# A change to a kernel

A Trainium2 kernel in raw Bass. Each change is traced through the code before it is run; then its result is given, and at the end why.

## The inputs

From the reference program:

~~~python
D_MODEL = 1024
BATCH = 1
SEQ = 128
DEPTH = 2
DEC_BATCH = 1
DEC_SEQ = 256
PAST_LEN = 128
GRID_W = 64
POOL_WIDTH = D_MODEL // 4
POOL_WINDOWS = (2, 4, 8, 16)
POOL_GROUPS = len(POOL_WINDOWS)
POOL_GC = POOL_WIDTH // POOL_GROUPS
ATTN_HEADS = 4
HEAD_DIM = 64
V_DIM = 2 * HEAD_DIM
ATTN_WIDTH = ATTN_HEADS * V_DIM
QK_WIDTH = ATTN_HEADS * 2 * HEAD_DIM
CONV_WIDTH = D_MODEL - POOL_WIDTH - ATTN_WIDTH
CONV_K = 31
MIX_WIDTH = POOL_WIDTH + ATTN_WIDTH + CONV_WIDTH
IN_WIDTH = POOL_WIDTH + 2 * QK_WIDTH + ATTN_WIDTH + 2 * CONV_WIDTH
AXIS_DIM = HEAD_DIM // 2
ROPE_THETA = 10000.0
N_GROUPS = 4
EXPERTS_PER_GROUP = 8
N_EXPERTS = N_GROUPS * EXPERTS_PER_GROUP
TOP_K = 2
EXPERT_FF = D_MODEL // 4
ALPHA = (2 * DEPTH) ** 0.25
BETA = (8 * DEPTH) ** -0.25
LN_EPS = 1e-5
Q_BLOCK = 128
kernel_name = "hybrid_pool_diffattn_conformer_hmoe_step"
~~~

The reference program's inputs, by name, type and shape:

~~~text
x_prompt: float32 [1, 128, 1024]
x_sample: float32 [1, 256, 1024]
cache_k: float32 [1, 2, 128, 4, 2, 64]
cache_v: float32 [1, 2, 128, 4, 128]
c: float32 [1, 1024]
c_ctx: float32 [1024]
w_mod: float32 [2, 1024, 6144]
b_mod: float32 [2, 6144]
w_in: float32 [2, 1024, 2304]
w_out: float32 [2, 1024, 1024]
pool_w: float32 [2, 4, 64, 64]
pool_scale: float32 [2, 256]
diff_lambda: float32 [2, 4, 64]
subln_g: float32 [2, 128]
conv_dw: float32 [2, 31, 256]
conv_ln_g: float32 [2, 256]
conv_ln_b: float32 [2, 256]
conv_pw: float32 [2, 256, 256]
ln1_g: float32 [2, 1024]
ln1_b: float32 [2, 1024]
ln2_g: float32 [2, 1024]
ln2_b: float32 [2, 1024]
router_grp: float32 [2, 1024, 4]
router_grp_b: float32 [2, 4]
router_exp: float32 [2, 1024, 32]
router_exp_b: float32 [2, 32]
w_gate: float32 [2, 32, 1024, 256]
w_up: float32 [2, 32, 1024, 256]
w_down: float32 [2, 32, 256, 1024]
~~~

## The kernel

This version passes the check below. Parts that the changes do not touch are left out, as marked.

~~~python
from contextlib import ExitStack
import math
import numpy as np
import concourse.bass as bass
from concourse import mybir
F32 = mybir.dt.float32
I32 = mybir.dt.int32
ALU = mybir.AluOpType
ACT = mybir.ActivationFunctionType
AX = mybir.AxisListType.X
ds = bass.ds
P = 128
D = 1024
# ... lines 14 to 17 left out
T = SEQ + LAT
NT = T // P
KD = D // P
GRID_W = 64
POOL = D // 4
# ... lines 23 to 27 left out
CONV = D - POOL - AW
TAPS = 31
AXIS = HD // 2
NG = 4
EPG = 8
NE = NG * EPG
FF = D // 4
ALPHA = (2 * DEPTH) ** 0.25
EPS = 1e-5
PAIRS = 2 * T
ST = PAIRS // P
W = 64
RING = 4
SLOT_COLS = 768
HALF = SLOT_COLS // 2
SLOT = KD * SLOT_COLS
NMOD = 6 * KD
MOD_STEPS = 6 * D // (2 * SLOT_COLS)
STEP_TILES = 2 * SLOT_COLS // P
GROUP_TILES = STEP_TILES // 4
USES = (4, 3, 3, 2)
MAIN_ROUNDS = NE // RING
# ... lines 50 to 56 stand in the diff
POOL_COLS = 2 * PP + SEQ + 2 * PP + LAT
POOL_LAT = 3 * PP + SEQ
POOL_N = POOL_COLS - 2 * PP
CP = TAPS // 2
GLU_COLS = 4 * CP + T
GLU_LAT = 3 * CP + SEQ
CONV_N = GLU_COLS - 2 * CP
CONV_LAT = 2 * CP + SEQ
VECS = [("b_mod", NMOD), ("pool_scale", POOL // P), ("subln_g", 1), ("conv_ln_g", CONV // P),
        ("conv_ln_b", CONV // P), ("ln1_g", KD), ("ln1_b", KD), ("ln2_g", KD), ("ln2_b", KD)]
VCOL, NVEC = {}, 0
for _name, _n in VECS:
    VCOL[_name] = NVEC
    NVEC += _n
CONST_COLS = [("ident", P), ("ones", P), ("rot", P), ("cos", LAT), ("sin", LAT),
              ("rank", NE), ("turns", MAX_TURNS), ("inv", 2 * POOL_N), ("tri", P), ("place", P),
              ("chunk", CHUNKS), ("sixty_fours", STEPS_64), ("tok", 2 * NT), ("tok_rank", 2 * NT), ("row", 1)]
def shape_constants():
    c = {}
    c["ident"] = np.eye(P)
# ... lines 77 to 79 left out
    half = AXIS // 2
    for j in range(P):
        if (j // half) % 2 == 0:
            rot[j + half, j] = -1.0
        else:
            rot[j - half, j] = 1.0
# ... lines 86 to 90 left out
    ang = coord[(p // AXIS) % 2, :] * inv[p % half][:, None]
# ... lines 92 to 95 left out
    c["chunk"] = np.tile(np.arange(CHUNKS), (P, 1))
# ... lines 97 to 101 left out
    c["turns"] = np.tile(np.arange(MAX_TURNS) * 2, (P, 1))
# ... lines 103 to 109 left out
    table = np.concatenate([c[n].reshape(P, k) for n, k in CONST_COLS], axis=1).astype(np.float32)
    lam = np.array([0.8 - 0.6 * math.exp(-0.3 * l) for l in range(DEPTH)])
    lam = np.stack([lam, 1.0 - lam], axis=-1)[:, None, :].repeat(P, axis=1).astype(np.float32)
    return table, lam
class Signal:
    def __init__(self, sem, per_layer, step=1, credit=0):
        self.sem, self.per_layer, self.step, self.credit = sem, per_layer, step, credit
    def at(self, l, n):
        return (l * self.per_layer + n) * self.step + self.credit
class Steps:
# ... lines 120 to 125 left out
    def check(self):
        assert self.n == self.raised.per_layer, (self.raised.sem, self.n, self.raised.per_layer)
DVE_STEPS = 191
def build(nc, g, consts, lam_dram, u_rows, y_pairs, y_prompt, y_sample, new_k, new_v):
    with ExitStack() as ctx:
        def sb(name, shape, dt=F32):
            return ctx.enter_context(nc.sbuf_tensor(name, shape, dt))
        def signal(name, per_layer, step=1, credit=0):
            return Signal(ctx.enter_context(nc.semaphore(name)), per_layer, step, credit)
        ring = sb("ring", [P, RING, SLOT])
# ... lines 136 to 138 left out
        XS = 6912
        arena = sb("arena", [P, 2 * XS])
        pool_sums = sb("pool_sums", [P, 4 * POOL_COLS])
# ... lines 142 to 158 left out
        extra_tab = sb("extra_tab", [1, LISTED], I32)
        turns_tab = sb("turns_tab", [1, DEPTH], I32)
        row_idx = sb("row_idx", [P, 2 * CHUNKS], I32)
        extra_idx = sb("extra_idx", [P, 2, 2], I32)
        C, at = {}, 0
        for name, n in CONST_COLS:
            C[name] = cst[:, at:at + n]
            at += n
        ident = C["ident"]
        def place(base, *sizes):
            out, at = [], base
            for n in sizes:
                out.append(arena[:, at:at + n])
                at += n
            return out, at
        (mixT, qT, kT, ckT), end = place(0, KD * T, HEADS * T, HEADS * T, HEADS * PAST)
        assert end <= XS
        (vrow, cv, ck_rows, apad, glu, cacc, probs, dw_rows), end = place(
            XS, NT * AW, AW, QK, 2 * POOL_COLS, 2 * GLU_COLS, 2 * CONV_N, 4 * T, CONV)
        assert end <= 2 * XS
# ... lines 179 to 186 left out
        csil = arena[:, XS + NT * AW + AW + QK + 2 * POOL_COLS:][:, 0:2 * T].rearrange("p (c n) -> p c n", c=2)
# ... lines 188 to 191 left out
        aT = uflat[:, 0:2 * T].rearrange("p (b k q) -> p b k q", b=2, k=NT)
        orow = uflat[:, 2 * T:2 * T + NT * AW].rearrange("p (t h e) -> p t h e", t=NT, h=HEADS)
        crow = uflat[:, 2 * T + NT * AW:2 * T + NT * AW + NT * CONV].rearrange("p (t n) -> p t n", t=NT)
        sumX = pool_sums[:, 0:2 * POOL_COLS].rearrange("p (c n) -> p c n", c=2)
        sumY = pool_sums[:, 2 * POOL_COLS:4 * POOL_COLS].rearrange("p (c n) -> p c n", c=2)
        mrow = arena[:, 0:2 * HALF].rearrange("p (b n) -> p b n", b=2)
        yk = arena[:, 0:NT * 2 * D].rearrange("p (t n) -> p t n", t=NT)
        urow = arena[:, XS:XS + NT * D].rearrange("p (t n) -> p t n", t=NT)
        ysum = urow
        hot = arena[:, XS + NT * D:XS + NT * D + 2 * NT * P].rearrange("p (i n) -> p i n", i=2 * NT)
        at_ = XS + NT * D + 2 * NT * P
        codes = arena[:, at_:at_ + 4 * NT * CHUNKS].rearrange("p (i n) -> p i n", i=2 * NT)
        at_ += 4 * NT * CHUNKS
# ... lines 205 to 211 stand in the diff
        hrow = arena[:, NT * 2 * D + FF:NT * 2 * D + 2 * FF].rearrange("p (b n) -> p b n", b=2)
        assert NT * 2 * D + 2 * FF <= XS and 2 * W == P and FF == 2 * P
        hT = krow[:, 0:FF].rearrange("p (b n) -> p b n", b=2)
        tri = C["tri"]
        ln_t = arena[:, XS + NT * AW:XS + NT * AW + (2 + KD) * T].rearrange("p (b n) -> p b n", b=2 + KD)
        xrow = arena[:, 0:NT * D].rearrange("p (t n) -> p t n", t=NT)
        at = [0]
        def rts(*shape):
            n = int(np.prod(shape))
            v = arena[:, at[0]:at[0] + n]
            at[0] += n
            return v if len(shape) == 1 else v.rearrange("p (a b) -> p a b", a=shape[0])
        lg = rts(NT, NG + NE)
        og = rts(NT, NG)
        gtmp = rts(NT, NG)
        o12 = rts(2 * NT, NE)
        o1, o2 = o12[:, 0:NT], o12[:, NT:]
        etmp, asg = rts(NT, NE), rts(NT, NE)
        prod = rts(2 * NT, NE)
        over = rts(NE, STEPS_64)
        over6 = rts(2 * NT, STEPS_64)
        ce, cb = rts(NE), rts(NE + 1)
        code_big = rts(2 * CHUNKS)
        upto = rts(LISTED, NE)
        r3 = sb("r3", [P, 12, NT])
        gmax, gsum, gw, m1, m2, cm, q, w1, w2, rq, gcm, _ = [r3[:, i, :] for i in range(12)]
        r6 = sb("r6", [P, 6, 2 * NT])
        c12, e12, r12, j12, p12, b12 = [r6[:, i, :] for i in range(6)]
# ... lines 240 to 246 stand in the diff
        bstat = sb("bstat", [P, NT, 6])
        cstat = sb("cstat", [P, NT, 4])
        rms = sb("rms", [P, 2, NT * HEADS])
        ps = ctx.enter_context(nc.psum_tensor("ps", [P, 8, 512], F32))
        s_cst = signal("const_loaded", 0, 16)
        s_xin = signal("x_rows_loaded", 0, 16)
        s_cin = signal("cond_loaded", 0, 16)
        s_xt = signal("x_turned", 0)
        s_ctl = signal("tables_zeroed", 0)
        s_crow = signal("cond_rows_silu", 0)
        s_cT = signal("cond_transposed", 0)
        s_sT = signal("cond_ready", 0)
        s_zero = signal("zeros_written", 0)
        vec_loaded = signal("vec_loaded", len(VECS) + 2, 16)
        vec_ready = signal("vec_transposed", 1, credit=1)
# ... lines 262 to 265 left out
        lam_ready = signal("lambda_ready", 1, credit=1)
# ... lines 267 to 271 left out
        slot_done = [signal(f"slot_done{s}", USES[s], credit=1) for s in range(RING)]
        slot_loaded = [signal(f"slot_loaded{s}", USES[s], 32) for s in range(RING)]
        glu_cols_loaded = signal("glu_columns_loaded", 1, 16)
        exp_loaded = [signal(f"expert_loaded{s}", 0, 16) for s in range(RING)]
# ... lines 276 to 330 left out
        u2_act = signal("u2_act", KD // 2)
        u2_dve = signal("u2_dve", KD // 2)
        logits_ready = signal("logits_ready", 1)
        urow_turned = signal("urow_turned", 6)
        urow_ready = signal("urow_ready", 6)
        gdiff = signal("group_diff", 1)
        gexp = signal("group_exp", 1)
        ediff = signal("expert_diff", 1)
        eexp = signal("expert_exp", 1)
        assign_ready = signal("assignment", 1)
        ranks_ready = signal("ranks", 1)
        codes_ready = signal("chunk_codes", 1)
        code_sums = signal("code_sums", 1)
# ... lines 344 to 351 stand in the diff
        h_ready = signal("h_rows_ready", 0, credit=2)
        h_turned = signal("h_turned", 0, credit=2)
# ... lines 354 to 361 stand in the diff
        out_k = signal("new_kv_stored", 2, 16)
        kv_free = signal("kv_rows_free", 1, credit=1)
        out_turned = signal("out_turned", 0)
        out_rows = signal("out_rows", 0)
        s_out = signal("y_stored", 0, 16)
        dve_self = signal("dve_step", DVE_STEPS)
        def engine_wait(eng):
            def wait(sig, l, n, alone=False):
                eng.wait_ge(sig.sem, sig.at(l, n))
                if alone:
                    eng.nop(nofuse=True)
            return wait
        def rounds_before(eng, l):
            turns = eng.value_load(turns_tab[0:1, 0:1], min_val=1, max_val=MAX_TURNS) if l else 0
            full = l * MAIN_ROUNDS
            return full, turns, lambda s: full + turns if s < 2 else full
# ... lines 378 to 381 left out
        slot = [ring[:, s, :].rearrange("p (k n) -> p k n", k=KD) for s in range(RING)]
        gate_w = [ring[:, s, 0:KD * FF].rearrange("p (k f) -> p k f", k=KD) for s in range(RING)]
        up_w = [ring[:, s, KD * FF:2 * KD * FF].rearrange("p (k f) -> p k f", k=KD) for s in range(RING)]
        gate_up_w = [ring[:, s, 0:2 * KD * FF].rearrange("p (j k f) -> p j k f", j=2, k=KD) for s in range(RING)]
        down_w = [ring[:, s, 2 * KD * FF:3 * KD * FF].rearrange("p (k n) -> p k n", k=2) for s in range(RING)]
# ... lines 387 to 397 left out
        def _(sp):
# ... lines 399 to 402 left out
            for l in range(DEPTH):
                before, turns_before, slot_before = rounds_before(sp, l)
                def load_slot(s, use, parts, first=None):
                    sp.wait_ge(slot_done[s].sem, slot_before(s) + l * USES[s] + (use + 1))
                    sp.nop(nofuse=True)
                    for i, (dst, src) in enumerate(parts):
                        sp.dma_start(dst, src).then_inc((first if first and i == 0 else slot_loaded[s]).sem, 16)
# ... lines 410 to 420 left out
                load_slot(0, 1, [(slot[0][:, :, POOL:SLOT_COLS], cols(w_in, c0, c0 + 2 * CONV, 0, KD)),
                                 (slot[0][:, 0:h2, 0:POOL], cols(w_in, 0, POOL, 0, h2)),
                                 (slot[0][:, h2:KD, 0:POOL], cols(w_in, 0, POOL, h2, KD))], first=glu_cols_loaded)
# ... lines 424 to 432 left out
                sp.dma_start(tail_w, cols(w_out, SLOT_COLS, D, 0, KD)).then_inc(tail_loaded.sem, 16)
                load_mod(2)
                load_mod(3)
                def load_experts(n, expert, used):
                    for i in range(n):
                        e = expert(i)
                        sp.wait_ge(slot_done[i].sem, used(i) + l * USES[i] + (USES[i] + 1))
                        sp.nop(nofuse=True)
                        sp.dma_start(gate_w[i], g["w_gate"][l:l + 1, ds(e, 1)].rearrange(
                            "o a (p k) f -> p (o a k) f", k=KD)).then_inc(exp_loaded[i].sem, 16)
                        sp.dma_start(up_w[i], g["w_up"][l:l + 1, ds(e, 1)].rearrange(
                            "o a (p k) f -> p (o a k) f", k=KD)).then_inc(exp_loaded[i].sem, 16)
                        sp.dma_start(down_w[i], g["w_down"][l:l + 1, ds(e, 1)].rearrange(
                            "o a (k p) n -> p (o a k) n", p=P)).then_inc(exp_loaded[i].sem, 16)
                with sp.Fori(0, MAIN_ROUNDS) as r:
                    load_experts(RING, lambda i: r * RING + i, lambda i: slot_before(i) + r)
                wait(chunks_ready, l, 1, alone=True)
                turns = turns_now(sp, l)
                with sp.Fori(0, turns) as r:
                    load_experts(2, lambda i: sp.value_load(extra_tab[0:1, ds(r * 2 + i, 1)], min_val=0, max_val=NE - 1),
                                 lambda i: slot_before(i) + MAIN_ROUNDS + r)
        @block.gpsimd
# ... lines 455 to 467 stand in the diff
                wait(vec_ready, l, 0, alone=True)
                for name, n in VECS:
                    pool.dma_start(vec_rows[VCOL[name]:VCOL[name] + n, :], row(name, n)).then_inc(vec_loaded.sem, 16)
                wait(lam_ready, l, 0, alone=True)
                pool.dma_start(lam_in[:], g["diff_lambda"][l:l + 1]).then_inc(vec_loaded.sem, 16)
                pool.dma_start(lam_c[:], lam_dram[l:l + 1].rearrange("o p c -> (o p) c")).then_inc(vec_loaded.sem, 16)
                wait(layer_x, l, KD, alone=True)
                pool.dma_start(dw_rows[0:TAPS, :], g["conv_dw"][l:l + 1].rearrange("o k n -> (o k) n")).then_inc(taps_loaded.sem, 16)
                pool.dma_start(ck_rows, g["cache_k"][0, l:l + 1].rearrange("o t h m d -> (o t) (h m d)")).then_inc(mix_loaded.sem, 16)
                pool.dma_start(cv, g["cache_v"][0, l:l + 1].rearrange("o t h e -> (o t) (h e)")).then_inc(mix_loaded.sem, 16)
                pool.dma_start(conv_pw[:], g["conv_pw"][l:l + 1].rearrange("o (k p) n -> p (o k) n", p=P)).then_inc(mix_loaded.sem, 16)
                for b in range(4):
# ... lines 480 to 483 left out
                    "o (k p) n -> p (o k) n", p=P)).then_inc(rt_loaded.sem, 16)
                pool.dma_start(router_w[:, :, NG:], g["router_exp"][l:l + 1].rearrange(
                    "o (k p) n -> p (o k) n", p=P)).then_inc(rt_loaded.sem, 16)
                pool.dma_start(router_b[0:NG, :], g["router_grp_b"][l:l + 1].rearrange("o n -> n o")).then_inc(rt_loaded.sem, 16)
                pool.dma_start(router_b[NG:, :], g["router_exp_b"][l:l + 1].rearrange("o n -> n o")).then_inc(rt_loaded.sem, 16)
                wait(ck_copied, l, 2, alone=True)
                pool.dma_start(new_k[0, l:l + 1].rearrange("o t h m d -> (o t) (h m d)"), krow[:]).then_inc(out_k.sem, 16)
                wait(proj_act, l, 13, alone=True)
                pool.dma_start(new_v[0, l:l + 1].rearrange("o t h e -> (o t) (h e)"), vrow[:, 0, :]).then_inc(out_k.sem, 16)
                for t in range(NT):
                    wait(urow_ready, l, 2 * t + 2, alone=True)
                    pool.dma_start(u_rows.rearrange("(t q h) n -> t q (h n)", t=NT, h=2)[t], urow[:, t, :]).then_inc(u_stored.sem, 16)
# ... lines 496 to 541 stand in the diff
                pool.dma_start(dst, xrow[:, t, :]).then_inc(s_out.sem, 16)
            pool.wait_ge(s_out.sem, 16 * NT)
        @block.tensor
        def _(pe):
            wait = engine_wait(pe)
            mm, tr = nc.tensor.matmul, nc.tensor.transpose
            pe.wait_ge(s_cst.sem, 16)
            pe.wait_ge(s_xin.sem, 32)
            for m in range(KD):
                for t in range(NT):
                    last = tr(ps[:, m, t * P:(t + 1) * P], xrow[:, t, m * P:(m + 1) * P], ident)
                last.then_inc(s_xt.sem, 1)
            pe.wait_ge(s_crow.sem, 1)
            pe.wait_ge(layer_x.sem, 1)
            for v in range(2):
                last = tr(ps[:, 0, 8 * v:8 * v + 8], krow[0:8, 256 + v * P:256 + (v + 1) * P], ident[0:8, 0:8])
# ... lines 558 to 561 left out
            for l in range(DEPTH):
                before, turns_before, slot_before = rounds_before(pe, l)
                def vectors():
                    wait(vec_loaded, l, len(VECS) + 2)
                    tr(ps[:, 6, 0:NVEC], vec_rows[:], ident[0:NVEC, 0:NVEC]).then_inc(vec_ready.sem, 1)
                def mod_product(j, bank, ks):
                    sa, sb_ = MOD_SLOTS[j]
                    if ks[0] == 0:
                        for s, use in zip(MOD_SLOTS[j], MOD_USE[j]):
                            pe.wait_ge(slot_loaded[s].sem, l * (32 * USES[s]) + 32 * (use + 1))
                    for k in ks:
                        both = sT[:, 2 * k:2 * k + 32]
                        for g_ in range(4):
# ... lines 575 to 578 left out
                            if k == KD - 1:
                                last.then_inc((slot_done[s] if g_ % 2 else mod_rows).sem, 1)
                def mod_turn(j, bank):
                    wait(mod_rows_copied, l, j + 1)
                    for i in range(GROUP_TILES):
                        last = tr(ps[:, bank, i * P:(i + 1) * P], mrow[:, j % 2, i * P:(i + 1) * P], ident)
# ... lines 585 to 620 left out
                for c in range(2):
                    last = tr(ps[:, 5, 32 * c:32 * c + TAPS], dw_rows[0:TAPS, c * P:(c + 1) * P], ident[0:TAPS, 0:TAPS])
                last.then_inc(dw_ready.sem, 1)
                pe.wait_ge(slot_loaded[0].sem, l * (32 * USES[0]) + 64)
# ... lines 625 to 627 left out
                project(5, 0, P, sig=slot_done[0])
                pe.wait_ge(slot_loaded[1].sem, l * (32 * USES[1]) + 64)
                for n in range(8):
                    if n == 6:
                        pe.wait_ge(slot_loaded[2].sem, l * (32 * USES[2]) + 64)
                    project(6 + n, 1 + n // 6, (n % 6) * P, sig=slot_done[1] if n == 5 else proj_ready)
                    if n >= 1:
                        rotate(n - 1)
                for t in range(NT):
                    project(14 + t, 2, 2 * P, rows=t, sig=slot_done[2] if t == NT - 1 else proj_ready)
# ... lines 638 to 643 left out
                for h in range(HEADS):
                    last = tr(ps[:, 2, h * P:(h + 1) * P], ck_rows[:, h * P:(h + 1) * P], ident)
                last.then_inc(ck_turned.sem, 1)
                wait(proj_act, l, 14)
                for h in range(HEADS):
                    last = tr(ps[:, 3, h * P:(h + 1) * P], kT[:, h, 0:SEQ], ident)
                last.then_inc(ck_turned.sem, 1)
                wait(conv_done, l, 1)
                for t in range(NT):
# ... lines 653 to 655 left out
                    for c in range(2):
                        last = tr(ps[:, 6 + t // 2, (t % 2) * CONV + c * P:(t % 2) * CONV + (c + 1) * P],
                                  cacc[:, c, a:a + P], ident)
# ... lines 659 to 675 left out
                def turn(u):
# ... lines 677 to 679 left out
                    for k in range(1 if u % NT == 0 else NT):
                        last = tr(ps[:, 4 + u % 2, k * P:(k + 1) * P], probs[:, u % 2, 0, k * P:(k + 1) * P], ident)
# ... lines 682 to 701 left out
                def conv_back():
                    wait(scores_used, l, NU)
                    for c in range(2):
                        for t in range(NT):
                            last = tr(ps[:, 2 + c, t * P:(t + 1) * P], crow[:, t, c * P:(c + 1) * P], ident)
# ... lines 707 to 726 left out
                for h in range(HEADS):
                    wait(o_normed, l, h + 1)
                    for t in range(NT):
                        last = tr(ps[:, (6 + h) % 8, t * P:(t + 1) * P], orow[:, t, h, :], ident)
# ... lines 731 to 746 left out
                pe.wait_ge(slot_loaded[3].sem, l * (32 * USES[3]) + 64)
                wait(tail_loaded, l, 1)
                for m in range(KD):
# ... lines 750 to 756 left out
                    last.then_inc({5: slot_done[3], 7: tail_used}.get(m, y1_ready).sem, 1)
# ... lines 758 to 766 left out
                for t in range(NT):
                    last = tr(ps[:, 5, t * (NG + NE):(t + 1) * (NG + NE)], lgT[:, t * P:(t + 1) * P],
                              ident[0:NG + NE, 0:NG + NE])
                last.then_inc(logits_ready.sem, 1)
                for n in range(6):
                    t, h = n // 2, n % 2
                    if n >= 4:
                        wait(urow_ready, l, n - 3)
                    for m in range(4):
                        last = tr(ps[:, n % 4, m * P:(m + 1) * P], uT[:, 4 * h + m, t * P:(t + 1) * P], ident)
                    last.then_inc(urow_turned.sem, 1)
                wait(assign_ready, l, 1)
                mm(ps[:, 7, 0:NT * NE], tri, asg_flat, start=True, stop=False, skip_group_check=True)
                for n in range(NT, 0, -1):
                    last = mm(ps[:, 7, (NT + 1 - n) * NE:(NT + 1) * NE], C["ones"], asg_flat[:, 0:n * NE], start=False,
                              stop=(n == 1), skip_group_check=True)
                last.then_inc(ranks_ready.sem, 1)
                wait(codes_ready, l, 1)
                for i in range(2 * NT):
                    last = mm(ps[:, 7, 0:2 * CHUNKS], hot[:, i, :], codes[:, i, :], start=(i == 0), stop=(i == 2 * NT - 1))
# ... lines 787 to 797 stand in the diff
                    pe.wait_ge(xc_ready.sem, done + (i + 3))
                    pe.wait_ge(h_ready.sem, done + (i + 1))
                    for k in range(KD):
                        for half in range(2):
                            last = mm(ps[W * half:W * (half + 1), i % 2, 0:2 * P].rearrange("p (j f) -> p j f", j=2),
                                      xc[:, i % 2, k, :], gate_up_w[s][:, :, k, half * P:(half + 1) * P],
                                      start=(k == 0), stop=(k == KD - 1), tile_position=(0, W * half))
                    last.then_inc(gu_ready.sem, 1)
                def turn_h(done, i):
                    pe.wait_ge(h_ready.sem, done + (i + 3))
                    pe.wait_ge(hT_ready.sem, done + (i + 1))
                    tr(ps[:, 2 + 5 * (i % 2), 0:P], hrow[:, i % 2, :], ident).then_inc(h_turned.sem, 1)
                def down(done, i, s):
                    pe.wait_ge(hT_ready.sem, done + (i + 3))
                    pe.wait_ge(y_rows.sem, done + (i + 1))
                    for f in range(2):
                        for half in range(2):
                            last = mm(ps[W * half:W * (half + 1), 3 + i % 2, :], hT[:, i % 2, f * W:(f + 1) * W],
                                      down_w[s][:, f, half * 512:(half + 1) * 512],
# ... lines 817 to 849 stand in the diff
                        wait(z_ready, l, KD + m - 3)
                    for t in range(NT):
                        last = tr(ps[:, m % 4, t * P:(t + 1) * P], ysum[:, t, m * P:(m + 1) * P], ident)
                    last.then_inc(y2_ready.sem, 1)
                    if m >= 1:
                        layer_norm(1, m - 1)
                layer_norm(1, KD - 1)
            wait(layer_x, DEPTH, KD)
            for n in range(2 * NT):
                t, h = n // 2, n % 2
                for m in range(4):
                    last = tr(ps[:, n, m * P:(m + 1) * P], xT[:, 4 * h + m, t * P:(t + 1) * P], ident)
                last.then_inc(out_turned.sem, 1)
        @block.scalar
        def _(act):
# ... lines 865 to 875 left out
            for l in range(DEPTH):
                before, turns_before, slot_before = rounds_before(act, l)
# ... lines 878 to 881 left out
                def mod_rows_out(j, bank):
                    wait(mod_rows, l, 2 * j + 2)
                    for s, use in zip(MOD_SLOTS[j], MOD_USE[j]):
                        act.wait_ge(slot_done[s].sem, slot_before(s) + l * USES[s] + (use + 1 + 1))
# ... lines 886 to 896 left out
                def proj_wait(n):
                    if n == 5:
                        act.wait_ge(slot_done[0].sem, slot_before(0) + l * USES[0] + (2 + 1))
                    elif n == 11:
                        act.wait_ge(slot_done[1].sem, slot_before(1) + l * USES[1] + (2 + 1))
                    elif n == 16:
                        act.wait_ge(slot_done[2].sem, slot_before(2) + l * USES[2] + (2 + 1))
# ... lines 904 to 919 left out
                wait(kv_free, l, 0)
# ... lines 921 to 980 left out
                def squares_root(which):
# ... lines 982 to 985 left out
                    fn(ln_t[:, 1, :], ps[:, 5, 0:T], ACT.Sqrt, bias=epsc[:], scale=1.0 / D).then_inc(root_ready.sem, 1)
# ... lines 987 to 997 left out
                fn(lgT, ps[0:NG + NE, 6, 0:T], ID, bias=router_b[:]).then_inc(logits_copied.sem, 1)
                wait(gdiff, l, 1)
                fn(gtmp, gtmp, ACT.Exp).then_inc(gexp.sem, 1)
                wait(out_k, l, 2)
                for n in range(6):
                    t, h = n // 2, n % 2
                    wait(urow_turned, l, n + 1)
                    dst = urow[:, t, :].rearrange("q (k p) -> q p k", k=KD)[:, h * 64:(h + 1) * 64, :]
                    fn(dst, ps[:, n % 4, :].rearrange("q (p k) -> q p k", k=KD), ID).then_inc(urow_ready.sem, 1)
                wait(ediff, l, 1)
                fn(q, q, ACT.Exp).then_inc(eexp.sem, 1)
                def silu(done, i):
# ... lines 1010 to 1030 stand in the diff
                    at_done = before * RING + NE + (turns_before + r) * 2
# ... lines 1032 to 1040 stand in the diff
                squares_root(1)
                for m in range(KD):
                    wait(normed, l, KD + m + 1)
                    fn(xT[:, m, :], uT[:, m, :], ID, bias=vcol("ln2_b", m), scale=vcol("ln2_g", m)).then_inc(layer_x.sem, 1)
            for n in range(2 * NT):
                t, h = n // 2, n % 2
                act.wait_ge(out_turned.sem, n + 1)
                fn(xrow[:, t, 512 * h:512 * h + 512], ps[:, n, :], ID).then_inc(out_rows.sem, 1)
        @block.vector
        def _(dve):
            wait = engine_wait(dve)
            v = nc.vector
            v.memset(sT[:, 2 * KD:], 0.0).then_inc(s_ctl.sem, 1)
            v.memset(epsc[:], EPS).then_inc(s_ctl.sem, 1)
            dve.wait_ge(s_ctl.sem, 2)
            for l in range(DEPTH):
                before, turns_before, slot_before = rounds_before(dve, l)
# ... lines 1058 to 1066 left out
                v.memset(arena[:, XS + NT * AW + AW + QK:XS + NT * AW + AW + QK + 2 * (POOL_COLS + GLU_COLS)],
# ... lines 1068 to 1215 left out
                def residual_norm(which):
                    o = which * KD
                    wait(mod_done, l, 2)
                    for m in range(KD):
# ... lines 1220 to 1222 left out
                        elif m == 5:
                            dve.wait_ge(slot_done[3].sem, slot_before(3) + l * USES[3] + (2 + 1))
# ... lines 1225 to 1234 left out
                    for m in range(KD):
                        v.scalar_tensor_tensor(uT[:, m, :], ps[:, 4, 0:T], -1.0 / D, uT[:, m, :], ALU.mult, ALU.add).then_inc(centred.sem, 1)
# ... lines 1237 to 1302 left out
                step(v.tensor_tensor(own_chunk, bn(C["chunk"], SIX, CHUNKS), bl(b12, SIX, CHUNKS), ALU.is_equal))
                own.add(v.tensor_tensor(codes[:, :, 0:CHUNKS], own_chunk, bl(C["tok"], SIX, CHUNKS), ALU.mult))
                v.tensor_tensor(codes[:, :, CHUNKS:], own_chunk, bl(C["tok_rank"], SIX, CHUNKS), ALU.mult).then_inc(codes_ready.sem, 1)
                nextra = cb[0:1, NE:NE + 1]
                own.add(v.tensor_tensor(upto[0:1], cb[0:1, 0:NE].unsqueeze(1).to_broadcast([1, LISTED, NE]),
                                        C["chunk"][0:1, 0:LISTED].unsqueeze(2).to_broadcast([1, LISTED, NE]), ALU.is_le))
                step(v.tensor_scalar(rnd[:, 0:MAX_TURNS], C["turns"][0:1], nextra, None, ALU.is_lt))
                own.add(v.tensor_reduce(extras_f[:], upto[0:1], AX, ALU.add))
                step(v.tensor_reduce(rnd[:, MAX_TURNS:], rnd[:, 0:MAX_TURNS], AX, ALU.add))
                wait(code_sums, l, 1)
                step(v.tensor_scalar(code_big, ps[:, 7, 0:2 * CHUNKS], 0.0, 100000.0, ALU.is_equal, ALU.mult))
                step(v.scalar_tensor_tensor(code_big, ps[:, 7, 0:2 * CHUNKS], 2.0, code_big, ALU.mult, ALU.add))
                v.tensor_scalar(row_idx[:], code_big, C["row"], None, ALU.add).then_inc(idx_ready.sem, 1)
                own.add(v.tensor_scalar(extra_tab[:], extras_f[:], -1.0, None, ALU.add))
                v.tensor_scalar(turns_tab[:, l:l + 1], rnd[:, MAX_TURNS:], 1.0, None, ALU.max).then_inc(chunks_ready.sem, 1)
                wait(gexp, l, 1)
                step(v.tensor_reduce(gsum, gtmp, AX, ALU.add))
                step(v.reciprocal(gw, gsum))
                wait(eexp, l, 1)
                step(v.tensor_scalar(rq, q, 1.0, None, ALU.add))
                step(v.reciprocal(cm, rq))
                step(v.tensor_tensor(w1, gw, cm, ALU.mult))
                step(v.tensor_tensor(w2, w1, q, ALU.mult))
                def copy_x(done, i):
                    dve.wait_ge(x_turned.sem, done + (i + 3))
                    dve.wait_ge(gu_ready.sem, done + (i + 1))
                    v.tensor_copy(xc[:, i % 2].rearrange("p (h j) n -> p j h n", h=2),
                                  ps[:, 5 + i % 2, :].rearrange("p (j h n) -> p j h n", j=4, h=2)).then_inc(xc_ready.sem, 1)
                def hidden(done, i):
                    dve.wait_ge(silu_ready.sem, done + (i + 1))
                    dve.wait_ge(h_turned.sem, done + (i + 1))
                    v.tensor_tensor(hrow[:, i % 2, :], sg[:, i % 2, :], ps[:, i % 2, P:2 * P], ALU.mult).then_inc(h_ready.sem, 1)
                def columns(done, i):
                    dve.wait_ge(h_turned.sem, done + (i + 3))
                    v.tensor_copy(hT[:, i % 2, :], ps[:, 2 + 5 * (i % 2), 0:P]).then_inc(hT_ready.sem, 1)
                def chunk(done, i, ahead, follow):
                    columns(done, i)
                    if ahead:
                        copy_x(done, i + 2)
                    if follow:
                        hidden(done, i + 1)
                done = before * RING + turns_before * 2
# ... lines 1345 to 1347 left out
                with dve.Fori(0, MAIN_ROUNDS - 1) as r:
                    for i in range(RING):
                        chunk(done + r * RING, i, True, True)
                for i in range(RING):
                    chunk(done + (NE - RING), i, i + 2 < RING, i + 1 < RING)
                wait(chunks_ready, l, 1)
                turns = turns_now(dve, l)
                with dve.Fori(0, turns) as r:
                    at_done = before * RING + NE + (turns_before + r) * 2
                    for i in range(2):
                        copy_x(at_done, i)
                    hidden(at_done, 0)
                    for i in range(2):
                        chunk(at_done, i, False, i == 0)
                for t in range(NT):
                    wait(y_loaded[t], l, 1)
                    step(v.tensor_scalar(ysum[:, t, :], yk[:, t, D:2 * D], w2[:, t:t + 1], None, ALU.mult))
                    v.scalar_tensor_tensor(ysum[:, t, :], yk[:, t, 0:D], w1[:, t:t + 1], ysum[:, t, :], ALU.mult, ALU.add).then_inc(y_sum.sem, 1)
# ... lines 1366 to 1370 left out
_OUTPUTS = [(1, SEQ, D), (1, LAT, D), (1, DEPTH, SEQ, HEADS, 2, HD), (1, DEPTH, SEQ, HEADS, VD)]
def kernel(**inputs):
# ... lines 1373 to 1386 left out
    u_rows = nc.dram_tensor("u_rows", (2 * T, D // 2), F32, kind="Internal").ap()
    y_pairs = nc.dram_tensor("y_pairs", (4 * T, D // 2), F32, kind="Internal").ap()
    build(nc, aps, aps["consts"], aps["lam"], u_rows, y_pairs, *outs)
    r = run(nc, [arrays], core_ids=[0])
    return tuple(r.results[0][f"out_{i}"] for i in range(len(_OUTPUTS)))
~~~

## The check

Each version is built for the chip and then run in the instruction-level simulator with its race detector on. The run must end, and the outputs must be finite and agree with the reference within bounds. A version can fail by a data race, a semaphore race, a deadlock, NaN or inf, wrong values, a read of memory that it has not written, or a refusal by the build. The simulator fills memory that was never written with NaN and refuses most reads of bytes that still belong to an earlier tile. The race detector takes semaphore waits and drains, with what follows from them, as order. Queue order serves between TensorE's matmuls and transposes, except in the row-tile case below; on another engine it does not order a compute instruction's write after an earlier compute instruction's read, whatever the distance. It also counts as data races, when nothing orders them, two engines on one PSUM bank and 32-partition quadrant, reads included; two matmuls from different row tiles of one tiling mode into one bank and quadrant; and two Pool instructions in which different Q7 cores both read or both write the same 16 partitions, the cores being counted from each operand's start partition. A wait on an engine's compute instruction covers its earlier compute instructions. Most reads of SBUF or PSUM bytes last written under another tensor's name are refused, padding included.

## Change 1, to the kernel above

~~~diff
--- before.py
+++ after.py
@@ -50,7 +50,8 @@
 MAX_EXTRAS = PAIRS // (W + 1)
 MAX_TURNS = -(-MAX_EXTRAS // 2)
 LISTED = 2 * MAX_TURNS
-CHUNKS = NE + LISTED
+CHUNKS = NE + LISTED + 2
+XBUFS = 4
 STEPS_64 = -(-T // W) - 1
 BIG = 1e30
 PP = 8
@@ -205,7 +206,7 @@
         own_chunk = arena[:, at_:at_ + 2 * NT * CHUNKS].rearrange("p (i n) -> p i n", i=2 * NT)
         at_ += 2 * NT * CHUNKS
         assert at_ <= 2 * XS
-        xg = pool_sums[:, 0:D].rearrange("p (b n) -> p b n", b=2)
+        xg = arena[:, NT * 2 * D - XBUFS * D // 2:NT * 2 * D].rearrange("p (b n) -> p b n", b=XBUFS)
         xc = tail[:, 0:2 * KD * W].rearrange("p (b k n) -> p b k n", b=2, k=KD)
         yrow = tail[:, 2 * KD * W:2 * KD * W + D].rearrange("p (b n) -> p b n", b=2)
         sg = arena[:, NT * 2 * D:NT * 2 * D + FF].rearrange("p (b n) -> p b n", b=2)
@@ -240,7 +241,7 @@
         c1, c2 = c12[:, 0:NT], c12[:, NT:]
         asg_flat = asg.rearrange("p t n -> p (t n)")
         lgT = arena[0:NG + NE, at[0]:at[0] + T]
-        assert at[0] + T <= NT * 2 * D
+        assert at[0] + T <= NT * 2 * D - XBUFS * D // 2
         small = sb("small", [P, 2, 2, 4])
         rnd = sb("rnd", [1, MAX_TURNS + 1])
         extras_f = sb("extras_f", [1, LISTED])
@@ -344,8 +345,8 @@
         idx_ready = signal("row_indices", 1)
         chunks_ready = signal("extra_list", 1)
         u_stored = signal("u_rows_stored", NT, 16)
-        xg_loaded = [signal(f"chunk_x_rows{b}", 0, 16) for b in range(2)]
-        x_turned = signal("chunk_x_turned", 0, credit=2)
+        xg_loaded = [signal(f"chunk_x_rows{b}", 0, 16) for b in range(XBUFS)]
+        x_turned = signal("chunk_x_turned", 0, credit=XBUFS)
         xc_ready = signal("chunk_x_copied", 0, credit=2)
         gu_ready = signal("gate_up_ready", 0, credit=2)
         silu_ready = signal("silu_ready", 0)
@@ -354,8 +355,7 @@
         hT_ready = signal("h_columns_ready", 0, credit=2)
         down_ready = signal("down_half_ready", 0)
         y_rows = signal("y_rows_copied", 0, credit=2)
-        y_stored = [signal(f"y_rows_stored{b}", 0, 16) for b in range(2)]
-        y_free = signal("y_rows_free", 0, credit=2)
+        y_stored = [signal(f"y_rows_stored{b}", 0, 16, credit=16) for b in range(2)]
         extra_copied = signal("extra_indices", 0)
         y_loaded = [signal(f"y_pairs_loaded{t}", 1, 16) for t in range(NT)]
         y_sum = signal("y_pairs_added", NT)
@@ -455,13 +455,12 @@
         def _(pool):
             wait = engine_wait(pool)
             nc.gpsimd.memset(pool_blk[:], 0.0).then_inc(s_zero.sem, 1)
-            nc.gpsimd.memset(pool_sums[:], 0.0).then_inc(s_zero.sem, 1)
             for sig in slot_done + [vec_ready, lam_ready, x_turned, xc_ready, gu_ready, h_ready, h_turned, hT_ready, y_rows,
-                                    y_free, kv_free]:
+                                    kv_free] + y_stored:
                 pool.sem_inc(sig.sem, sig.credit)
             pool.dma_start(krow[0:8, 0:P], g["c"][0].rearrange("(k p) -> k p", p=P)).then_inc(s_cin.sem, 16)
             pool.dma_start(krow[0:8, P:2 * P], g["c_ctx"].rearrange("(k p) -> k p", p=P)).then_inc(s_cin.sem, 16)
-            pool.wait_ge(s_zero.sem, 2)
+            pool.wait_ge(s_zero.sem, 1)
             for l in range(DEPTH):
                 def row(name, n):
                     return g[name][l:l + 1].rearrange("o (k p) -> (o k) p", p=P)
@@ -496,46 +495,39 @@
                 wait(out_k, l, 2, alone=True)
                 pool.sem_inc(kv_free.sem, 1)
                 before, turns_before, _ = rounds_before(pool, l)
-                def fetch(idx, done, half, i):
-                    pool.wait_ge(x_turned.sem, done + (i + 1))
+                done = before * RING + turns_before * 2
+                def fetch(idx, turned, b):
+                    pool.wait_ge(x_turned.sem, turned)
                     pool.nop(nofuse=True)
-                    pool.indirect_dma_start(xg[:, i % 2, :], None, u_rows, bass.IndirectOffsetOnAxis(ap=idx, axis=0),
-                                            bounds_check=2 * T - 1, oob_is_err=False).then_inc(xg_loaded[i % 2].sem, 16)
-                def put(idx, done, half, i, first=False):
-                    pool.wait_ge(y_rows.sem, done + (i + 3))
+                    pool.indirect_dma_start(xg[:, b, :], None, u_rows, bass.IndirectOffsetOnAxis(ap=idx, axis=0),
+                                            bounds_check=2 * T - 1, oob_is_err=False).then_inc(xg_loaded[b].sem, 16)
+                def put(idx, copied, b):
+                    pool.wait_ge(y_rows.sem, copied)
                     pool.nop(nofuse=True)
-                    pool.indirect_dma_start(y_pairs, bass.IndirectOffsetOnAxis(ap=idx, axis=0), yrow[:, i % 2, :], None,
-                                            bounds_check=4 * T - 1, oob_is_err=False).then_inc(y_stored[i % 2].sem, 16)
-                def freed(half, i):
-                    pool.wait_ge(y_stored[i % 2].sem, (half + (i // 2 + 1)) * 16)
-                    pool.sem_inc(y_free.sem, 1)
-                done, half = before * RING + turns_before * 2, before * RING // 2 + turns_before
+                    pool.indirect_dma_start(y_pairs, bass.IndirectOffsetOnAxis(ap=idx, axis=0), yrow[:, b, :], None,
+                                            bounds_check=4 * T - 1, oob_is_err=False).then_inc(y_stored[b].sem, 16)
                 wait(u_stored, l, NT)
                 wait(idx_ready, l, 1, alone=True)
-                for i in range(2):
-                    fetch(row_idx[:, i:i + 1], done, half, i)
+                for i in range(XBUFS):
+                    fetch(row_idx[:, i:i + 1], done + (i + 1), i)
                 for i in range(NE):
-                    if i + 2 < NE:
-                        fetch(row_idx[:, i + 2:i + 3], done, half, i + 2)
-                    put(row_idx[:, CHUNKS + i:CHUNKS + i + 1], done, half, i)
-                    if i >= 1:
-                        freed(half, i - 1)
-                freed(half, NE - 1)
+                    if i + XBUFS < NE + 2:
+                        fetch(row_idx[:, i + XBUFS:i + XBUFS + 1], done + (i + XBUFS + 1), i % XBUFS)
+                    put(row_idx[:, CHUNKS + i:CHUNKS + i + 1], done + (i + 3), i % 2)
                 wait(chunks_ready, l, 1, alone=True)
                 turns = turns_now(pool, l)
                 with pool.Fori(0, turns) as r:
-                    at_done = before * RING + NE + (turns_before + r) * 2
-                    at_half = (before * RING + NE) // 2 + (turns_before + r)
+                    first = done + (NE + r * 2)
                     for i in range(2):
-                        nc.gpsimd.tensor_copy(extra_idx[:, i, 0:1], row_idx[:, ds(NE + (r * 2 + i), 1)])
+                        nc.gpsimd.tensor_copy(extra_idx[:, i, 0:1], row_idx[:, ds(NE + (r * 2 + (i + 2)), 1)])
                         nc.gpsimd.tensor_copy(extra_idx[:, i, 1:2], row_idx[:, ds(CHUNKS + NE + (r * 2 + i), 1)]).then_inc(extra_copied.sem, 1)
                     pool.wait_ge(extra_copied.sem, (turns_before + r) * 2 + 2)
                     for i in range(2):
-                        fetch(extra_idx[:, i, 0:1], at_done, at_half, i)
+                        fetch(extra_idx[:, i, 0:1], first + (i + XBUFS + 1), i)
                     for i in range(2):
-                        put(extra_idx[:, i, 1:2], at_done, at_half, i)
+                        put(extra_idx[:, i, 1:2], first + (i + 3), i)
                     for i in range(2):
-                        freed(at_half, i)
+                        pool.wait_ge(xg_loaded[i].sem, (turns_before + r) * 16 + ((l + 1) * (NE // XBUFS) + l + 2) * 16)
             for t in range(NT):
                 pool.wait_ge(out_rows.sem, 2 * t + 2)
                 dst = y_prompt[0] if t == 0 else y_sample[0, (t - 1) * P:t * P, :]
@@ -787,11 +779,11 @@
                 last.then_inc(code_sums.sem, 1)
                 wait(urow_ready, l, 6)
                 wait(idx_ready, l, 1)
-                def turn_x(done, half, i):
-                    pe.wait_ge(xg_loaded[i % 2].sem, (half + (i // 2 + 1)) * 16)
+                def turn_x(done, loaded, i, b):
+                    pe.wait_ge(xg_loaded[b].sem, loaded)
                     pe.wait_ge(xc_ready.sem, done + (i + 1))
                     for c in range(4):
-                        last = tr(ps[:, 5 + i % 2, c * P:(c + 1) * P], xg[:, i % 2, c * P:(c + 1) * P], ident)
+                        last = tr(ps[:, 5 + i % 2, c * P:(c + 1) * P], xg[:, b, c * P:(c + 1) * P], ident)
                     last.then_inc(x_turned.sem, 1)
                 def gate_up(done, used, i, s):
                     pe.wait_ge(exp_loaded[s].sem, used * 48 + 48)
@@ -817,33 +809,37 @@
                                       start=(f == 0), stop=(f == 1), tile_position=(0, W * half))
                             if f == 1:
                                 last.then_inc((slot_done[s] if half else down_ready).sem, 1)
-                def chunk(done, half, used, i, ahead, follow):
+                def chunk(done, loaded, used, i, ahead, follow):
                     turn_h(done, i)
                     if ahead:
-                        turn_x(done, half, i + 2)
+                        turn_x(done, loaded(i + 2), i + 2, (i + 2) % XBUFS)
                     down(done, i, i % RING)
                     if follow:
                         gate_up(done, used((i + 1) % RING) + (i + 1) // RING, i + 1, (i + 1) % RING)
-                done, half = before * RING + turns_before * 2, before * RING // 2 + turns_before
+                done = before * RING + turns_before * 2
+                def rows_loaded(i, b, r=0):
+                    extras = (turns_before + l) if b < 2 else 0
+                    return (extras + (l * (NE // XBUFS) + i // XBUFS + 1) + r) * 16
                 for i in range(2):
-                    turn_x(done, half, i)
+                    turn_x(done, rows_loaded(i, i), i, i)
                 gate_up(done, slot_before(0), 0, 0)
                 with pe.Fori(0, MAIN_ROUNDS - 1) as r:
                     for i in range(RING):
-                        chunk(done + r * RING, half + r * (RING // 2), lambda s: slot_before(s) + r, i, True, True)
-                last_done, last_half = done + (NE - RING), half + (NE - RING) // 2
+                        chunk(done + r * RING, lambda j: rows_loaded(j, j % XBUFS, r), lambda s: slot_before(s) + r, i, True, True)
+                last_done = done + (NE - RING)
                 for i in range(RING):
-                    chunk(last_done, last_half, lambda s: slot_before(s) + (MAIN_ROUNDS - 1), i, i + 2 < RING, i + 1 < RING)
+                    chunk(last_done, lambda j: rows_loaded(NE - RING + j, j % XBUFS), lambda s: slot_before(s) + (MAIN_ROUNDS - 1), i,
+                          i + 2 < RING, i + 1 < RING)
                 wait(chunks_ready, l, 1)
                 turns = turns_now(pe, l)
                 with pe.Fori(0, turns) as r:
-                    at_done, at_half = before * RING + NE + (turns_before + r) * 2, (before * RING + NE) // 2 + (turns_before + r)
+                    at_done = before * RING + NE + (turns_before + r) * 2
                     used = lambda s: slot_before(s) + (MAIN_ROUNDS + r)
                     for i in range(2):
-                        turn_x(at_done, at_half, i)
+                        turn_x(at_done, (turns_before + r) * 16 + ((l + 1) * (NE // XBUFS) + l + 1) * 16, i, i)
                     gate_up(at_done, used(0), 0, 0)
                     for i in range(2):
-                        chunk(at_done, at_half, used, i, False, i == 0)
+                        chunk(at_done, None, used, i, False, i == 0)
                 wait(y_sum, l, NT)
                 for m in range(KD):
                     if m >= 4:
@@ -1010,21 +1006,21 @@
                     act.wait_ge(gu_ready.sem, done + (i + 3))
                     act.wait_ge(h_ready.sem, done + (i + 1))
                     fn(sg[:, i % 2, :], ps[:, i % 2, 0:P], ACT.Silu).then_inc(silu_ready.sem, 1)
-                def take(done, used, i):
+                def take(done, half, used, i):
                     act.wait_ge(down_ready.sem, done + (i + 1))
                     act.wait_ge(slot_done[i].sem, used(i) + l * USES[i] + (USES[i] + 1 + 1))
-                    act.wait_ge(y_free.sem, done + (i + 1))
+                    act.wait_ge(y_stored[i % 2].sem, (half + (i // 2 + 1)) * 16)
                     fn(yrow[:, i % 2, :], ps[:, 3 + i % 2, :], ID).then_inc(y_rows.sem, 1)
-                done = before * RING + turns_before * 2
+                done, half = before * RING + turns_before * 2, before * RING // 2 + turns_before
                 silu(done, 0)
                 with act.Fori(0, MAIN_ROUNDS - 1) as r:
                     for i in range(RING):
                         silu(done + r * RING, i + 1)
-                        take(done + r * RING, lambda s: slot_before(s) + r, i)
+                        take(done + r * RING, half + r * (RING // 2), lambda s: slot_before(s) + r, i)
                 for i in range(RING):
                     if i + 1 < RING:
                         silu(done + (NE - RING), i + 1)
-                    take(done + (NE - RING), lambda s: slot_before(s) + (MAIN_ROUNDS - 1), i)
+                    take(done + (NE - RING), half + (NE - RING) // 2, lambda s: slot_before(s) + (MAIN_ROUNDS - 1), i)
                 wait(chunks_ready, l, 1)
                 turns = turns_now(act, l)
                 with act.Fori(0, turns) as r:
@@ -1032,9 +1028,9 @@
                     silu(at_done, 0)
                     silu(at_done, 1)
                     for i in range(2):
-                        take(at_done, lambda s: slot_before(s) + (MAIN_ROUNDS + r), i)
+                        take(at_done, (before * RING + NE) // 2 + (turns_before + r), lambda s: slot_before(s) + (MAIN_ROUNDS + r), i)
                 for b in range(2):
-                    act.wait_ge(y_stored[b].sem, ((before * RING + NE) // 2 + (turns_before + turns)) * 16)
+                    act.wait_ge(y_stored[b].sem, ((before * RING + NE) // 2 + (turns_before + turns) + 1) * 16)
                 for t in range(NT):
                     act.dma_start(yk[:, t, :], y_pairs.rearrange("(t q r) n -> t q (r n)", t=NT, r=4)[t]).then_inc(y_loaded[t].sem, 16)
                 scale_x()
~~~

### Trace

1. Hunks, in order.
- Constants: T=384, NT=3, NE=32, MAX_EXTRAS=11, MAX_TURNS=6, LISTED=12. CHUNKS goes 44 to 46; XBUFS=4.
- `xg`: from `pool_sums[:, 0:D]` (two buffers) to `arena[:, 4096:6144]`, four buffers of 512 columns.
- `lgT` assert: bound 6144 becomes 4096.
- Signals: `xg_loaded` has four, `x_turned` credit is 4, `y_stored` credit is 16, `y_free` is gone.
- Pool prologue: `pool_sums` memset removed, `y_stored` credits added, `s_zero` wait 2 to 1.
- Pool expert loop: fetch four ahead plus two extras; `freed` removed; each turn prefetches the next one and waits on `xg_loaded`.
- TensorE: `turn_x` takes explicit counts. ScalarE: `take` waits on `y_stored` directly; final wait gains 1.

2. Is there space? Routing temporaries: lg 108, og and gtmp 24, o12 192, etmp and asg 192, prod 192, over 160, over6 30, ce and cb 65, code_big 92, upto 384. The sum is 1439; with lgT 1823, below 4096. Codes end at 6912+3072+768+552+276=11580, below 13824. The code sums in PSUM bank 7 use 92 columns. SBUF growth is a few dozen bytes per partition. The two asserts hold.

3. Chunks 44 and 45: real extras stop at index 42, so their code sum is 0 and `ALU.is_equal, ALU.mult` gives 100000, out of bounds and skipped. The last turn r=5, i=1 reads `row_idx` column 32+13=45, inside 46. The put column is at most 46+43=89, inside 92.

4. Does TensorE read NaN where a fetch skips rows? `place(0, KD * T, HEADS * T, HEADS * T, ...)` puts qT at 3072:4608 and kT at 4608:6144. They cover 4096:6144 under the same tensor name, and their use in attention precedes the fetches. Skipped rows therefore hold finite old values, and the result rows belonging to them are skipped by the put. TensorE reads qT and kT before it raises `code_sums`, which precedes `idx_ready`, on which Pool waits.

5. The removed memset: could the pooling sums read a column of `pool_sums` that only the memset wrote? The writers of sumX and sumY are in left-out lines, so this remains open, without a finding.

6. `xg_loaded` counts. Main fetches 0..33 give buffers 0 and 1 nine each, buffers 2 and 3 eight each. Layer l, main chunk i, b<2: `turns_before + l + 8l + i//4 + 1 + r`, i.e. 9l plus earlier turns plus own number. First trip, j=4, r=0: 2, right. Middle, r=3, j=5: 5 for chunk 17, right. Last, chunk 31, b=3: 8l+8, right. Turn r: TensorE needs 9(l+1)+tb+r, and `8(l+1)+l+1` agrees. Pool's closing wait is one higher, matching its prefetch.

7. `x_turned`: fetch i+4 waits for done+i+5, credit 4, so chunk i has been turned before its buffer is overwritten. Fetch 32 at i=28 waits done+33, after 29 turns. In turn 0, the fetch waits done+32+i+5, after chunk 32+i is turned. In layer 1, done=32+2tb and fetch 3 waits 36+2tb, exactly the total left by layer 0. No increment from a later fetch can fill an earlier wait.

8. `y_stored`: take i waits `(half + i//2 + 1) * 16`; with 16 of credit, i=0 in layer 0 needs 16 and i=2 needs 32, after put 0. Turn r gives 16(l+1)+tb+r+1, right. The final wait equals all puts plus credit. One put per semaphore is in flight.

9. Deadlock? Pool step j issues fetch j+4 and then put j, which needs take j. TensorE at chunk i needs fetch i+2, issued at step i-2, behind put i-3. Take i-3 depends on nothing later than that. The extra turns find their rows prefetched. No cycle appears.

10. `freed` removed: which orders went with it? It made Pool wait for each put before going on. In a turn, the put's index is `extra_idx[:, i, 1:2]`. Turn r+1 opens with `nc.gpsimd.tensor_copy(extra_idx[:, i, 1:2], ...)`. Between them stands only `pool.wait_ge(xg_loaded[i].sem, ...)`, which covers the fetches, issued before the puts. Formerly `freed` waited on `y_stored`. Now the read of the put's indices is not ordered with the next turn's overwrite. This occurs when turns is at least 2; how many extras the inputs give cannot be formed here. Across layers the ScalarE wait on `y_stored` and the layer chain order it.

11. The unconsumed prefetch. With turns=1, turn 0 fetches chunks 34 and 35 into buffers 0 and 1, arena 4096:5120. TensorE never turns these. The next user of those bytes is `act.dma_start(yk[:, t, :], ...)` at t=2, columns 4096:6144. Before it ScalarE waits only on `y_stored[b]`. Pool's wait on `xg_loaded` comes after the puts and signals nobody. Does completion of the put cover the fetch? The Trainium skill's DMA page says that a DMA's data is known to have landed through its own completion semaphore, and that placing two DMAs on one queue is no substitute. It also says the increment is a strongly ordered write on each engine and that SWDGE posts on all 16, so silicon may well be safe. The check's stated order, however, is semaphore waits and drains, with what follows from them, and queue order between TensorE's matmuls and transposes. Between the fetch's write and the `yk` load's write ScalarE then has no wait on the fetch's own semaphore.

12. Correction to step 11's weight: the final prefetch's rows are all out of bounds, since turns covers every extra. If only moved rows are recorded, no bytes collide. If the destination pattern is recorded, the bytes overlap on every run, in layer 0 already.

13. The other readers of the region: TensorE's xg reads precede its down products, hence the takes, puts and `y_stored`; the `yk` load is ordered after them. The next layer's fetches follow `u_stored` and `idx_ready`. These hold.

14. Weighing: the counts and values agree, so wrong values, a hang or a semaphore race are not expected. Two orders are in doubt: the last prefetch into arena 4096:5120 against the `yk[:, 2, :]` load, at any number of turns, and the put's index read against the next turn's `tensor_copy`, from two turns up. The first would be met in layer 0 if destinations count as written and the waits on the puts do not cover the fetch; otherwise the second depends on the number of turns. The forecast is a data race, with a real chance of a pass if skipped rows leave no trace and one turn suffices.

Verdict before the run: it fails with a data race (chance of passing: 36 in 100).

### Result

The version read memory that it had not written, or went out of bounds.

~~~text
RuntimeError: Attempt to read data for psum tensor ps (id: 1) accessed memory that's partially uninitialized
~~~

## Trying a fix

The message names a read of PSUM tensor `ps` where part of the data was never written. Change 1 raises the credit of `x_turned` from 2 to XBUFS = 4 and adapts Pool's fetch waits, but `copy_x` on VectorE still waits for `done + (i + 3)`. Chunk i is turned only when the count is 4 + done + i + 1 = done + i + 5. In layer 0, chunks 0 and 1 ask for 3 and 4, which the credit alone gives, so `copy_x` may read all 512 columns of bank 5 or 6 before `turn_x` fills them. The printed earlier uses of bank 5 reach at most column 384, hence likely "partially". The repair must make VectorE count the same credit. Lowering the credit would undo the four-deep fetch. No other printed consumer of `x_turned` has the old constant.

~~~diff
--- before.py
+++ after.py
@@ -1321,5 +1321,5 @@
                 step(v.tensor_tensor(w2, w1, q, ALU.mult))
                 def copy_x(done, i):
-                    dve.wait_ge(x_turned.sem, done + (i + 3))
+                    dve.wait_ge(x_turned.sem, done + (i + 1 + XBUFS))
                     dve.wait_ge(gu_ready.sem, done + (i + 1))
                     v.tensor_copy(xc[:, i % 2].rearrange("p (h j) n -> p j h n", h=2),
~~~

With the wait at done + i + 5, each copy follows the turn of its own chunk, in the main rounds and in the turns. TensorE turns chunks 0 and 1 before it needs their copies, so no cycle arises. The early failure could have hidden two orders: the last prefetch against the `yk` load, and the put's index read against the next `tensor_copy`. The removed `pool_sums` memset also rests on unprinted lines. A pass is somewhat likelier than a race. Chance of passing: 64 in 100.

The patched version stopped with an error in the simulator.

~~~text
RuntimeError: Attempt to update semaphore #218 y_rows_stored0 in software dma but it must start at 0 and instead its value is 16
~~~

### A second try, on top of the first

The first fault is gone: the PSUM read no longer stops the run, and another fault that it hid now shows. The simulator wants a semaphore raised by a software DMA to start at 0, but `y_rows_stored0`, semaphore #218, stands at 16. That 16 is the credit that change 1 gave `y_stored` and that Pool adds in its prologue, before the first `put`. The other credited signals printed are not raised by DMAs. The repair drops the credit and takes one from both ScalarE counts: `take` i needs `half + i // 2` earlier puts, 0 at first, and the final wait needs exactly all puts. This still needs no `freed`. Steps 10 and 11 name two orders that the stop could hide, so Pool waits for each turn's puts and ScalarE for the last prefetch.

~~~diff
--- before.py
+++ after.py
@@ -356,5 +356,5 @@
         down_ready = signal("down_half_ready", 0)
         y_rows = signal("y_rows_copied", 0, credit=2)
-        y_stored = [signal(f"y_rows_stored{b}", 0, 16, credit=16) for b in range(2)]
+        y_stored = [signal(f"y_rows_stored{b}", 0, 16) for b in range(2)]
         extra_copied = signal("extra_indices", 0)
         y_loaded = [signal(f"y_pairs_loaded{t}", 1, 16) for t in range(NT)]
@@ -457,5 +457,5 @@
             nc.gpsimd.memset(pool_blk[:], 0.0).then_inc(s_zero.sem, 1)
             for sig in slot_done + [vec_ready, lam_ready, x_turned, xc_ready, gu_ready, h_ready, h_turned, hT_ready, y_rows,
-                                    kv_free] + y_stored:
+                                    kv_free]:
                 pool.sem_inc(sig.sem, sig.credit)
             pool.dma_start(krow[0:8, 0:P], g["c"][0].rearrange("(k p) -> k p", p=P)).then_inc(s_cin.sem, 16)
@@ -529,4 +529,5 @@
                     for i in range(2):
                         pool.wait_ge(xg_loaded[i].sem, (turns_before + r) * 16 + ((l + 1) * (NE // XBUFS) + l + 2) * 16)
+                        pool.wait_ge(y_stored[i].sem, ((before * RING + NE) // 2 + (turns_before + r) + 1) * 16)
             for t in range(NT):
                 pool.wait_ge(out_rows.sem, 2 * t + 2)
@@ -1010,5 +1011,5 @@
                     act.wait_ge(down_ready.sem, done + (i + 1))
                     act.wait_ge(slot_done[i].sem, used(i) + l * USES[i] + (USES[i] + 1 + 1))
-                    act.wait_ge(y_stored[i % 2].sem, (half + (i // 2 + 1)) * 16)
+                    act.wait_ge(y_stored[i % 2].sem, (half + i // 2) * 16)
                     fn(yrow[:, i % 2, :], ps[:, 3 + i % 2, :], ID).then_inc(y_rows.sem, 1)
                 done, half = before * RING + turns_before * 2, before * RING // 2 + turns_before
@@ -1031,5 +1032,6 @@
                         take(at_done, (before * RING + NE) // 2 + (turns_before + r), lambda s: slot_before(s) + (MAIN_ROUNDS + r), i)
                 for b in range(2):
-                    act.wait_ge(y_stored[b].sem, ((before * RING + NE) // 2 + (turns_before + turns) + 1) * 16)
+                    act.wait_ge(y_stored[b].sem, ((before * RING + NE) // 2 + (turns_before + turns)) * 16)
+                    act.wait_ge(xg_loaded[b].sem, (turns_before + turns) * 16 + (l + 1) * (NE // XBUFS + 1) * 16)
                 for t in range(NT):
                     act.dma_start(yk[:, t, :], y_pairs.rearrange("(t q r) n -> t q (r n)", t=NT, r=4)[t]).then_inc(y_loaded[t].sem, 16)
~~~

Both semaphores now start at 0, and every wait names the puts already issued: 16 per buffer and layer, plus one per turn. The first `take` waits for 0, which is harmless. The added waits count 9 fetches per layer plus the turns and depend on nothing later, so no cycle arises. Open risks are a semaphore race in layer 1 or a fault on unprinted lines; the run already got past layer 0's pooling without the memset. Chance of passing: 80 in 100.

The patched version passed the check.

The run confirms that VectorE's count and the zero start of `y_stored` suffice together with two added waits; the patched version was not run on a chip. The patch cures both faults and keeps the four buffers. The second try says that both added waits count 9 fetches per layer. Only ScalarE's does; Pool's counts 16 puts per buffer and layer, plus one per turn. ScalarE's added wait was not tested without Pool's. ScalarE's on `xg_loaded[b]` is probably more order than a chip needs, as the last prefetch moves no row. Pool gives up starting a turn while puts are open.

## Why change 1 failed

The deciding rule is arithmetic from the code: a consumer's count is the credit plus completed turns. Before the change, credit 2 and `i + 3` meant that chunk i had been transposed. With credit 4 the unchanged wait in `copy_x` passes two transposes too early.

On a chip `xc` could receive stale PSUM, and a read overlapping the transpose is a `PSUM_COLLISION` by the Trainium skill's PSUM page. Its DMA page wants a DMA's semaphore at 0 at first use; formerly `y_free` carried the credit.

The trace in hindsight. Step 7 went wrong. It tested `x_turned` only at Pool's `fetch`; the semaphore's other waiter, `copy_x`, was visited by no step. Step 1 had listed "`x_turned` credit is 4", and the VectorE wait is printed with no diff line on it. Step 14's "The counts and values agree" is therefore false. Neither failing run reported the data race that step 14 forecast.

Step 8 recounted `y_stored` with "16 of credit" and found it right. The values did match, but it did not ask whether a semaphore that a DMA raises may hold a credit at all.

Step 10's fault looks real: nothing in the failing version orders the put's index read before the next turn's `tensor_copy`. The patched version adds Pool's wait on `y_stored[i]`, whose value covers this turn's own put. The case needs two turns, and no run isolates it.

Step 11's pair, the unused prefetch against the `yk` load, now has a wait on the fetch's own semaphore, `xg_loaded[b]`. No run shows that it was needed. Step 12's reason, that all those rows are out of bounds, agrees with the printed arithmetic and speaks against bytes colliding on a chip; the lines that number the extra chunks are left out.

To carry over. When a change alters a semaphore's starting credit, list every engine that waits on it, including those in unchanged code, and recompute each wait value for chunk 0 from the new credit. A semaphore that a software DMA, one issued from Pool, raises must stand at 0 at its first use by such a DMA, so put the starting allowance into the wait counts or into another semaphore.
